# A change to a kernel

A Trainium2 kernel in raw Bass. Each change is traced through the code before it is run; then its result is given, and at the end why.

## The inputs

From the reference program:

~~~python
D_MODEL = 1024
BATCH = 1
SEQ = 512
DEPTH = 1
HEAD_DIM = 64
SB_HEADS = 8
SA_HEADS = 8
SA_KV_HEADS = 2
IDX_HEADS = 8
IDX_DIM = 32
TOPK_MAX = 256
Q_BLOCK = 128
D_FF = 4 * D_MODEL
EPS = 1e-6
SB_W = SB_HEADS * HEAD_DIM
SA_QW = SA_HEADS * HEAD_DIM
SA_KVW = SA_KV_HEADS * HEAD_DIM
IDX_QW = IDX_HEADS * IDX_DIM
SPLIT_SIZES = (SB_W, SB_W, SB_W, SA_QW, SA_KVW, SA_KVW, IDX_QW, IDX_DIM, IDX_HEADS, D_MODEL, D_MODEL)
PROJ_W = SB_W * 3 + SA_QW + 2 * SA_KVW + IDX_QW + IDX_DIM + IDX_HEADS + 2 * D_MODEL
kernel_name = "hybrid_stickbreak_dsa_gated_block"
_drawn_inputs = setup_inputs
def setup_inputs(seed: int = 0) -> dict:
    key = jax.random.key(seed)
    ks = jax.random.split(key, 16)
    L = DEPTH
    def nrm(k, shape, fan_in):
        return jax.random.normal(k, shape, jnp.float32) * (fan_in ** -0.5)
    def gain(k, shape):
        return 1.0 + 0.02 * jax.random.normal(k, shape, jnp.float32)
    return {
        "x": jax.random.normal(ks[0], (BATCH, SEQ, D_MODEL), jnp.float32),
        "norm_mix": gain(ks[1], (L, D_MODEL)),
        "w_in": nrm(ks[2], (L, D_MODEL, PROJ_W), D_MODEL),
        "q_norm_sb": gain(ks[3], (L, HEAD_DIM)),
        "k_norm_sb": gain(ks[4], (L, HEAD_DIM)),
        "q_norm_sa": gain(ks[5], (L, HEAD_DIM)),
        "k_norm_sa": gain(ks[6], (L, HEAD_DIM)),
        "w_branch_sb": nrm(ks[7], (L, SB_W, D_MODEL), SB_W),
        "w_branch_sa": nrm(ks[8], (L, SA_QW, D_MODEL), SA_QW),
        "w_out": nrm(ks[9], (L, D_MODEL, D_MODEL), D_MODEL),
        "norm_mlp": gain(ks[10], (L, D_MODEL)),
        "w_ff1": nrm(ks[11], (L, D_MODEL, D_FF), D_MODEL),
        "w_ff2": nrm(ks[12], (L, D_FF, D_MODEL), D_FF),
    }
def setup_inputs(seed=0):
    import zlib
    import numpy as np
    out = dict(_drawn_inputs(seed))
    spreads = {}
    factors = {'q_norm_sb': 8.0, 'k_norm_sb': 8.0, 'q_norm_sa': 8.0, 'k_norm_sa': 8.0, 'norm_mlp': 3.367}
    for name, (base, spread) in spreads.items():
        noise = np.random.default_rng([zlib.crc32(name.encode()), seed]).standard_normal(out[name].shape)
        drawn = base * np.exp(spread * noise) if base else spread * noise
        out[name] = __import__('jax').numpy.asarray(drawn.astype(out[name].dtype))
    for name, factor in factors.items():
        out[name] = (out[name] * factor).astype(out[name].dtype)
    return out
~~~

## The kernel

This version passes the check below. Parts that the changes do not touch are left out, as marked.

~~~python
from contextlib import ExitStack
import concourse.bass as bass
from concourse import mybir
ALU = mybir.AluOpType
ACT = mybir.ActivationFunctionType
AX = mybir.AxisListType
F32 = mybir.dt.float32
F32R = mybir.dt.float32r
I32 = mybir.dt.int32
BF16 = mybir.dt.bfloat16
P = 128
S = 512
D = 1024
FF = 4 * D
TB = S // P
KD = D // P
HD = 64
SBH = 8
SAH, SAKV = 8, 2
GQ = SAH // SAKV
IXH, IXD = 8, 32
TOPK = min(256, S // 4)
EPS = 1e-6
MASKED = -1e30
TAKEN = -3e38
C_QSB, C_KSB, C_VSB, C_QSA, C_KVI = 0, 512, 1024, 1536, 2048
C_KW = 2560
C_GATE = 2600
RAW, CUT, SLAB = 4, 2, 2048
GROUPS = [C_KVI, C_QSB, C_KSB, C_QSA, C_VSB]
KVI, QSB, KSB, QSA, VSB = range(5)
SL_PROJ = 0
SL_GATE = SL_PROJ + 2 * len(GROUPS)
SL_BR = SL_GATE + 8
SL_OUT = SL_BR + 4
SL_FF = SL_OUT + 4
FG = 4
SL_END = SL_FF + 8 * FG
ZCOL = [0, 512, 1024, 896]
ZW = 1280
WARM = (8, 13)
def block_kernel(nc, x, norm_mix, w_in, q_norm_sb, k_norm_sb, q_norm_sa, k_norm_sa,
                 w_branch_sb, w_branch_sa, w_out, norm_mlp, w_ff1, w_ff2, out):
    ctx = ExitStack()
    with ctx:
        def sb(name, shape, dt, where=ctx):
            return where.enter_context(nc.sbuf_tensor(name, shape, dt))
        def sem(name):
            return ctx.enter_context(nc.semaphore(name))
        raw = sb("raw", [P, RAW, SLAB], F32)
        cut_hi = sb("cut_hi", [P, CUT, SLAB], F32R)
        cut_lo = sb("cut_lo", [P, CUT, SLAB], F32R)
        a_hi = sb("a_hi", [P, KD, S], F32R)
        a_lo = sb("a_lo", [P, KD, S], F32R)
        gates = sb("gates", [P, 16, S], F32)
        qz_sb = sb("qz_sb", [P, SBH, S], F32)
# ... lines 57 to 97 left out
        def slot(j, n=1):
            return gates[:, j:j + n, :].rearrange("p a b -> p (a b)")
        x_tok = gates[:, 0:8, :].rearrange("p (m a) b -> p m (a b)", m=TB)
        xres = x_tok
        SQ = 8
        def rows_t(u):
            return slot((10 if u < 8 else 12) + u % 2)
# ... lines 105 to 107 left out
        qixT = [slot(3), slot(4)]
        kw_sb = slot(6)
        kz_ix = gates[:, 12:16, :]
# ... lines 111 to 114 left out
        MOFF = [0, 128, 384, 768]
        topmask = [topm[:, MOFF[b]:MOFF[b] + (b + 1) * P] for b in range(TB)]
# ... lines 117 to 122 left out
        ps = ctx.enter_context(nc.psum_tensor("ps", [P, 8 * S], F32))
        def bank(j, a=0, b=S):
            return ps[:, j * S + a:j * S + b]
# ... lines 126 to 129 left out
        hi_done, lo_done, half_done = sem("hi_done"), sem("lo_done"), sem("half_done")
# ... lines 131 to 136 left out
        proj_done, sq_done, ss_done, hr_done = sem("proj_done"), sem("sq_done"), sem("ss_done"), sem("hr_done")
        proj_out, tr_done, tr_out = sem("proj_out"), sem("tr_done"), sem("tr_out")
        kix_done, kix_out, kix_rep, wT_done, w_ready = sem("kix_done"), sem("kix_out"), sem("kix_rep"), sem("wT_done"), sem("w_ready")
        rel_done, relu_done, score_done, causal_done, mask_ready, kix_zero, q_zero = sem("rel_done"), sem("relu_done"), sem("score_done"), sem("causal_done"), sem("mask_ready"), sem("kix_zero"), sem("q_zero")
# ... lines 141 to 153 left out
        def rows(w, r0, nk, c0, nc_):
            return w[r0:r0 + nk * P, c0:c0 + nc_].rearrange("(k p) c -> p k c", p=P)
        x_d = x[0]
        win, wsb, wsa, wout, wf1, wf2 = w_in[0], w_branch_sb[0], w_branch_sa[0], w_out[0], w_ff1[0], w_ff2[0]
        def slab_source(i):
# ... lines 159 to 163 left out
            if i < SL_OUT:
# ... lines 165 to 168 left out
                return [(64 * g, 64, 4, wsa[256 * g:256 * g + 256, c0:c0 + 512].rearrange("(r d) c -> d r c", d=HD))
                        for g in range(SAKV)]
            if i < SL_FF:
                n, half = divmod(i - SL_OUT, 2)
                return [(0, P, 4, rows(wout, half * 512, 4, n * 512, 512))]
            g, j = divmod(i - SL_FF, 8)
            if j < 4:
                return [(0, P, 8, rows(wf1, 0, 8, 1024 * g + 256 * j, 256))]
            n, half = divmod(j - 4, 2)
            return [(0, P, 4, rows(wf2, 1024 * g + half * 512, 4, n * 512, 512))]
        def slab_arrived(i):
            n = sum(len(slab_source(j)) for j in range(i % RAW, i + 1, RAW))
            return raw_in[i % RAW], 16 * n
        def slab_used(i):
            if i < SL_GATE:
                g, half = divmod(i - SL_PROJ, 2)
                return (proj_done, 4 * g + 4) if half or g == 0 else (half_done, g)
            if i < SL_BR:
                return gate_done, 2 * (i - SL_GATE) + 2
            if i < SL_OUT:
                return br_done, 4 * (i - SL_BR) + 4
            if i < SL_FF:
                n, half = divmod(i - SL_OUT, 2)
                return (wo_done, 4 * n + 4) if half or n == 1 else (half_done, len(GROUPS))
            g, j = divmod(i - SL_FF, 8)
            if j < 4:
                return f1_done, 8 * g + 2 * j + 2
            n, half = divmod(j - 4, 2)
            return (f2_done, 8 * g + 4 * n + 4) if half else (half_done, len(GROUPS) + 2 * g + n + 1)
        def cut_slot(i, part, k, nk):
            w = SLAB // nk
            slab = part[:, i % CUT, :]
            if i == SL_FF:
                slab = cut3_hi if part is cut_hi else cut3_lo
            return slab[:, k * w:(k + 1) * w]
        def act_cut(i):
            nc.scalar.wait_ge(*slab_arrived(i))
            if i >= CUT and i != SL_FF:
                nc.scalar.wait_ge(*slab_used(i - CUT))
            nc.scalar.activation(cut_slot(i, cut_hi, 0, 1), raw[:, i % RAW, :], ACT.Copy).then_inc(hi_done, 1)
        def dve_cut(i):
            nc.vector.wait_ge(hi_done, i + 1)
            nc.vector.tensor_tensor(cut_slot(i, cut_lo, 0, 1), raw[:, i % RAW, :], cut_slot(i, cut_hi, 0, 1).bitcast(F32),
                                    ALU.subtract).then_inc(lo_done, 1)
        def stationary_weights(i, k, nk, col, dst, rhs_hi, rhs_lo, start, stop):
            w_hi = cut_slot(i, cut_hi, k, nk)[:, col:col + P]
            w_lo = cut_slot(i, cut_lo, k, nk)[:, col:col + P]
            nc.tensor.matmul(dst, w_hi, rhs_hi, start=start, stop=False)
            nc.tensor.matmul(dst, w_hi, rhs_lo, start=False, stop=False)
            return nc.tensor.matmul(dst, w_lo, rhs_hi, start=False, stop=stop)
        def moving_weights(i, k, dst, l_hi, l_lo, start, stop):
            w_hi, w_lo = cut_slot(i, cut_hi, k, 4), cut_slot(i, cut_lo, k, 4)
            nc.tensor.matmul(dst, l_hi, w_hi, start=start, stop=False)
            nc.tensor.matmul(dst, l_hi, w_lo, start=False, stop=False)
            return nc.tensor.matmul(dst, l_lo, w_hi, start=False, stop=stop)
        def sa_head(n):
            r, g = divmod(n % 8, SAKV)
            return GQ * g + r
        block = ctx.enter_context(nc.Block())
        @block.sync
        def _(sp):
            def load(i):
                if i >= RAW:
                    sp.wait_ge(lo_done, i - RAW + 1)
                for p0, np_, nk, src in slab_source(i):
                    dst = raw[p0:p0 + np_, i % RAW, :].rearrange("p (k c) -> p k c", k=nk)
                    sp.dma_start(dst, src).then_inc(raw_in[i % RAW], 16)
            sp.dma_start(x_tok[:, 0, :], x_d[0:P, :]).then_inc(x_in[0], 16)
            sp.dma_start(gain_rows[0:8, :], norm_mix[0].rearrange("(a b) -> a b", b=P)).then_inc(gains_in, 16)
# ... lines 238 to 251 left out
            for q in range(4):
                sp.dma_start(kz_ix[32 * q:32 * q + 32, q, :], kw_sb[0:IXD, :]).then_inc(kix_rep, 16)
            for i in range(6, SL_OUT + 4):
                load(i)
# ... lines 256 to 266 left out
        def _(pool):
            count = [0]
            def link(ins):
                count[0] += 1
                ins.then_inc(pool_self, 1)
                pool.wait_ge(pool_self, count[0])
            pool.memset(minus_half[:, :], -0.5)
            link(pool.memset(ident[:, :], 0.0))
            pool.affine_select(out=ident[:, :], in_=ident[:, :], compare_op=ALU.not_equal, fill=1.0, base=0,
                               pattern=[[-1, P]], channel_multiplier=1).then_inc(ident_done, 1)
            pool.memset(const_f[:, 0, :], -1.0)
            pool.memset(const_f[:, 1, :], -1.0)
            link(pool.memset(const_f[:, 2, :], 0.0))
            pool.affine_select(out=const_f[:, 0, :], in_=const_f[:, 0, :], compare_op=ALU.is_ge, fill=0.0, base=0,
                               pattern=[[-1, P]], channel_multiplier=1)
            pool.affine_select(out=const_f[:, 2, :], in_=const_f[:, 2, :], compare_op=ALU.is_gt, fill=MASKED, base=0,
                               pattern=[[1, P]], channel_multiplier=-1).then_inc(const_made, 1)
            def rows_rsqrt(m):
                pool.wait_ge(row_sq, m + 1)
                link(pool.tensor_scalar(row_ms[:, m:m + 1], row_ss[:, m:m + 1], 1.0 / D, EPS, ALU.mult, ALU.add))
                pool.tensor_tensor(row_r[:, m:m + 1], row_ms[:, m:m + 1], minus_half[:, 0:1],
                                   ALU.pow).then_inc(row_ready, 1)
            for m in range(TB):
                rows_rsqrt(m)
            n_norm = 0
            for g in range(4):
                if g == QSB:
                    for b in range(1, TB):
                        pool.wait_ge(score_done, 8 * b)
                        diag = topmask[b][:, b * P:(b + 1) * P]
                        pool.affine_select(out=diag, in_=diag, compare_op=ALU.is_ge, fill=MASKED, base=0,
                                           pattern=[[-1, P]], channel_multiplier=1).then_inc(causal_done, 1)
                nh = 2 if g == KVI else 8
                for m in range(TB):
                    if g == KVI and m == 2:
                        pool.memset(kz_ix, 0.0).then_inc(kix_zero, 1)
                        pool.memset(kz_sa[:, :, :], 0.0).then_inc(q_zero, 1)
                    pool.wait_ge(ss_done, n_norm + 1)
                    j = n_norm % 2
                    link(pool.tensor_scalar(head_ms[:, j, 0:nh], head_ss[:, j, 0:nh], 1.0 / HD, EPS, ALU.mult, ALU.add))
                    pool.tensor_tensor(head_r[:, j, 0:nh], head_ms[:, j, 0:nh], minus_half[:, 0:nh],
                                       ALU.pow).then_inc(hr_done, 1)
                    n_norm += 1
                if g == KVI:
                    pool.memset(qz_sb[:, :, :], 0.0).then_inc(q_zero, 1)
                if g == QSB:
                    link(pool.iota(dist_i, pattern=[[-1, S]], base=S - P, channel_multiplier=1))
                    pool.tensor_copy(dist[:, :], dist_i).then_inc(dist_done, 1)
                    link(pool.memset(topmask[0], 0.0))
                    pool.affine_select(out=topmask[0], in_=topmask[0], compare_op=ALU.is_ge, fill=MASKED, base=0,
                                       pattern=[[-1, P]], channel_multiplier=1).then_inc(mask0, 1)
            pool.wait_ge(z_done, 8)
            for n in range(32):
# ... lines 320 to 323 left out
                if n % 8 == 0:
                    if b:
                        pool.wait_ge(mask_ready, b)
                    link(pool.tensor_scalar(bias, dist[:, (3 - b) * P:S], -0.5, None, ALU.mult))
                    pool.tensor_tensor(bias, bias, topmask[b], ALU.add).then_inc(bias_done, 1)
                else:
                    pool.wait_ge(bias_done, n)
                    pool.tensor_scalar(bias, sa_bias[(n - 1) % 4][:, 0:w], 2.0 ** (sa_head(n - 1) - sa_head(n)), None,
                                       ALU.mult).then_inc(bias_done, 1)
            for f in range(8):
# ... lines 334 to 337 left out
            for c in range(FF // P):
                pool.wait_ge(f1_hi, c + 1)
                pool.tensor_tensor(a_lo[:, c % KD, :], ff_sq[c % 2], a_hi[:, c % KD, :].bitcast(F32),
                                   ALU.subtract).then_inc(f1_cut, 1)
        @block.scalar
        def _(act):
            A = nc.scalar.activation
            def norm_square(m, src, junk):
                A(junk, src, ACT.Square, accum_out=row_ss[:, m:m + 1]).then_inc(row_sq, 1)
            def norm_hi(u, dst):
                m, hf = divmod(u % 8, 2)
                act.wait_ge(nt_gained, u + 1)
                A(dst[:, 4 * hf:4 * hf + 4, m * P:(m + 1) * P],
                  rows_t(u).rearrange("p (a b) -> p a b", a=4), ACT.Copy).then_inc(nt_hi, 1)
            nc.scalar.preload_act_table_set("natural_log_exp_and_others")
            for m in range(TB):
# ... lines 354 to 357 left out
                if m == 0:
                    act.wait_ge(gain_t, 1)
                    A(gain[:, :], bank(7, 0, 20), ACT.Copy).then_inc(gain_ready, 1)
                    norm_hi(0, a_hi)
                    norm_hi(1, a_hi)
# ... lines 363 to 370 left out
            for j in (16, 18):
                A(gain[:, j:j + 1], gain[:, j:j + 1], ACT.Copy, scale=HD ** -0.5).then_inc(gain_ready, 1)
            act.wait_ge(kw_in, 16)
            A(kw_hi, kw_raw, ACT.Copy).then_inc(kw_hi_done, 1)
            def square(n):
                g, m = divmod(n, TB)
                act.wait_ge(proj_done, n + 1)
                if n >= 1:
                    act.wait_ge(ss_done, n)
                w = P if g == KVI else S
                A(slot(2)[:, 0:w], bank(m, 0, w), ACT.Square).then_inc(sq_done, 1)
            def turned(n):
# ... lines 383 to 385 left out
                if g == KVI:
# ... lines 387 to 389 left out
                    A(qixT[0][:, t], bank(b, P, 2 * P), ACT.Copy)
                    A(qixT[1][:, t], bank(b, 2 * P, 3 * P), ACT.Copy).then_inc(tr_out, 1)
                elif g == QSB:
                    for q in range(2):
                        p = slice(64 * q, 64 * q + 64)
                        ins = A(qz_sb[p, q::2, t], bank(b)[p, :].rearrange("p (a b) -> p a b", a=4), ACT.Copy,
                                scale=gain[p, 16:17])
                    ins.then_inc(tr_out, 1)
                else:
                    dst, gj = {KSB: (kT_sb, 17), QSA: (qT_sa, 18)}[g]
                    A(dst[:, :, t], bank(b).rearrange("p (a b) -> p a b", a=4), ACT.Copy,
                      scale=gain[:, gj:gj + 1]).then_inc(tr_out, 1)
            for g in range(5):
                if g == KVI:
                    for m in range(3):
                        square(m)
                else:
                    if g == QSB:
                        act.wait_ge(gain_ready, 3)
                        act.wait_ge(q_zero, 1)
                    if g == KSB:
                        act.wait_ge(q_zero, 2)
                    for m in range(TB):
                        turned(4 * (g - 1) + m)
                if g != QSB:
                    act_cut(2 * g + 2)
                if g == QSB:
                    act.wait_ge(wT_done, 1)
                    A(w_tok[:, :, :], bank(7, 0, TB * IXH).rearrange("p (a b) -> p a b", a=TB), ACT.Copy,
                      scale=IXH ** -0.5).then_inc(w_ready, 1)
                    for u in range(24):
                        w = (u // 8 + 2) * P
                        act.wait_ge(rel_done, u + 1)
                        if u >= 2:
                            act.wait_ge(score_done, u - 1)
                        A(rel[u % 2][:, 0:w], bank(6 + u % 2, 0, w), ACT.Relu, scale=IXD ** -0.5).then_inc(relu_done, 1)
                        if u == 7:
                            act_cut(2 * g + 2)
                if g < 4:
                    for m in range(3 if g == KVI else 0, TB):
                        square(4 * g + m)
                act_cut(2 * g + 3)
            def zset(h):
                return ps[:, 3 * (h % 2) * S:3 * (h % 2) * S + ZW]
            def log_part(h):
                act.wait_ge(z_done, h + 1)
                if h >= 2:
                    act.wait_ge(tri_done, h - 1)
                buf = lg[:, h % 2, :]
                A(buf, zset(h), ACT.Abs).then_inc(act_self, 1)
                act.wait_ge(act_self, 2 * h + 1)
                A(buf, buf, ACT.Exp, scale=-1.0).then_inc(act_self, 1)
                act.wait_ge(act_self, 2 * h + 2)
                A(buf, buf, ACT.Ln, bias=1.0).then_inc(ln_done, 1)
            def gate_out(f):
                act.wait_ge(gate_done, f + 1)
                A(gates[:, f, :], bank(7), ACT.Exp, scale=-1.0).then_inc(gate_exp, 1)
            glns = [0]
            def gate_sigmoid(f):
                act.wait_ge(gate_exp, f + 1)
                A(gates[:, f, :], gates[:, f, :], ACT.Ln, bias=1.0).then_inc(gate_ln, 1)
                glns[0] += 1
                act.wait_ge(gate_ln, glns[0])
                A(gates[:, f, :], gates[:, f, :], ACT.Exp, scale=-1.0).then_inc(gsb_ready if f < 8 else gsa_ready, 1)
            log_part(0)
            for h in range(SBH):
                if h % 2 == 0 and h:
                    act_cut(SL_GATE + 1 + h // 2)
                if h < 7:
                    log_part(h + 1)
# ... lines 460 to 464 left out
            for n in range(32 + 2):
                if n < 32:
                    w, j = (n // 8 + 1) * P, n % 4
                    act.wait_ge(smax_done, n + 1)
                    A(sa_s[j][:, 0:w], sa_s[j][:, 0:w], ACT.Exp, bias=snmax[:, j:j + 1], scale=-1.0,
                      accum_out=sum_p[:, j:j + 1]).then_inc(p_done, 1)
                if n >= 2:
                    q = n - 2
                    b, u = q // 8, q // 4
                    act.wait_ge(pt_done, q + 1)
                    if u >= 2:
                        act.wait_ge(pv_done, u - 1)
                    A(pT[u % 2][:, q % 2, 0:b + 1, q % 4 // 2, :],
                      bank(2 + q % 2, 0, (b + 1) * P).rearrange("p (a b) -> p a b", b=P), ACT.Copy).then_inc(pt_out, 1)
                    if q % 4 == 3 and q < 31:
                        gate_out(8 + q // 4)
                if n % 8 == 4 and n < 32:
                    act_cut(SL_GATE + 5 + n // 8)
                if n % 4 == 1 and n < 32:
                    gate_sigmoid(n // 4)
                if n % 4 == 3 and n >= 7:
                    gate_sigmoid(7 + n // 4)
            act.wait_ge(pv_done, 8)
            act.wait_ge(pt_out, 32)
            act.wait_ge(osb_out, 4)
            for c in range(8):
                if c == 4:
                    act.wait_ge(osa_out, 8)
                A(b_hi[:, c, :], (oT_sb if c < 4 else qT_sa)[:, c % 4, :], ACT.Copy).then_inc(o_hi, 1)
            gate_out(15)
            gate_sigmoid(15)
            act_cut(SL_BR + 1)
            for q in range(4):
                if q < 4:
                    act_cut(SL_BR + 2 + q)
                if q % 2:
                    for j in range(4):
                        f = 4 * (q // 2) + j
                        act.wait_ge(mg_sum, f + 1)
                        A(a_hi[:, f, :], gates[:, f, :], ACT.Copy).then_inc(mg_hi, 1)
            act_cut(SL_OUT + 2)
            act_cut(SL_OUT + 3)
            act_cut(SL_FF)
            for m in range(TB + 1):
                if m < TB:
# ... lines 510 to 516 left out
            def ff1_hidden(c):
                act.wait_ge(f1_done, c + 1)
                A(ff_relu[c % 2], bank(6 + c % 2), ACT.Relu).then_inc(f1_relu, 1)
                act.wait_ge(f1_sq, c + 1)
                A(a_hi[:, c % KD, :], ff_sq[c % 2], ACT.Copy).then_inc(f1_hi, 1)
            for g in range(FG):
                for j in range(8):
# ... lines 524 to 530 left out
        def _(dve):
            count = [0]
            def link(ins):
                count[0] += 1
                ins.then_inc(dve_self, 1)
                dve.wait_ge(dve_self, count[0])
            V = nc.vector
# ... lines 538 to 543 left out
            def norm_scale(m, dst, src):
                dve.wait_ge(row_ready, m + 1)
                V.tensor_scalar(dst, src, row_r[:, m:m + 1], None, ALU.mult).then_inc(row_scaled, 1)
            def norm_gain(u, g0):
                hf = u % 2
                dve.wait_ge(nt_done, u + 1)
                if u >= 2:
                    dve.wait_ge(nt_cut, u - 1)
                V.tensor_tensor(rows_t(u).rearrange("p (a b) -> p a b", a=4),
                                bank(4 + u % 2).rearrange("p (a b) -> p a b", a=4),
                                gain[:, g0 + 4 * hf:g0 + 4 * hf + 4].unsqueeze(2).to_broadcast([P, 4, P]),
                                ALU.mult).then_inc(nt_gained, 1)
            def norm_lo(u, hi, lo):
                m, hf = divmod(u % 8, 2)
                at = (slice(None), slice(4 * hf, 4 * hf + 4), slice(m * P, (m + 1) * P))
                dve.wait_ge(nt_hi, u + 1)
                V.tensor_tensor(lo[at], rows_t(u).rearrange("p (a b) -> p a b", a=4), hi[at].bitcast(F32),
                                ALU.subtract).then_inc(nt_cut, 1)
            def norm_block(m, g0, hi, lo):
                for u in (2 * m, 2 * m + 1):
                    norm_gain(u, g0)
                for u in (2 * m, 2 * m + 1):
                    norm_lo(u, hi, lo)
# ... lines 567 to 576 left out
            dve.wait_ge(kw_hi_done, 1)
            V.tensor_tensor(kw_lo, kw_raw, kw_hi.bitcast(F32), ALU.subtract).then_inc(kw_cut, 1)
            def topk_steps():
                for b in range(1, TB):
                    dve.wait_ge(causal_done, b)
                    for r in range(TOPK // 8):
                        link(V.max(best8[:, :], topmask[b]))
                        link(V.match_replace(out=topmask[b], in_to_replace=best8[:, :], in_values=topmask[b],
                                             imm_value=TAKEN))
                        yield
                    V.tensor_scalar(topmask[b], topmask[b], TAKEN * 0.5, MASKED, ALU.is_gt, ALU.mult).then_inc(mask_ready, 1)
                    yield
            steps = topk_steps()
            def topk(n):
                for _ in range(n):
                    next(steps, None)
            def head_sums(n):
                g, m = divmod(n, TB)
                nh = 2 if g == KVI else 8
                dve.wait_ge(sq_done, n + 1)
                if n >= 2:
                    dve.wait_ge(hr_done, n - 1)
                V.tensor_reduce(head_ss[:, n % 2, 0:nh], slot(2)[:, 0:nh * HD].rearrange("p (h d) -> p h d", d=HD),
                                AX.X, ALU.add).then_inc(ss_done, 1)
            def head_scaled(n):
                g, m = divmod(n, TB)
                nh = 2 if g == KVI else 8
                if n >= 2:
                    dve.wait_ge(tr_done, n - 1)
                dve.wait_ge(hr_done, n + 1)
                r = head_r[:, n % 2, 0:nh]
                if g == KVI:
                    V.tensor_copy(v_sa[:, m, :], bank(m, P, 2 * P))
                    V.tensor_copy(tok[n % 2][:, P:3 * P], bank(m, 2 * P, 4 * P))
                if g == QSA:
                    V.tensor_tensor(tok[n % 2].rearrange("p (r g d) -> p g r d", g=2, d=HD),
                                    bank(m).rearrange("p (g r d) -> p g r d", g=2, d=HD),
                                    r.rearrange("p (g r) -> p g r", g=2).unsqueeze(3).to_broadcast([P, 2, 4, HD]),
                                    ALU.mult).then_inc(proj_out, 1)
                else:
                    V.tensor_tensor(tok[n % 2][:, 0:nh * HD].rearrange("p (h d) -> p h d", d=HD),
                                    bank(m, 0, nh * HD).rearrange("p (h d) -> p h d", d=HD),
                                    r.unsqueeze(2).to_broadcast([P, nh, HD]), ALU.mult).then_inc(proj_out, 1)
            for g in range(5):
                if g == KVI:
                    head_sums(0)
                    head_scaled(0)
                    head_sums(1)
                    head_scaled(1)
                    head_sums(2)
                if g != QSB:
                    dve_cut(2 * g + 2)
                if g == QSB:
                    dve.wait_ge(w_ready, 1)
                    for u in range(24):
                        b, h = u // 8 + 1, u % 8
                        dve.wait_ge(relu_done, u + 1)
                        src, wgt = rel[u % 2][:, 0:(b + 1) * P], w_tok[:, b, h:h + 1]
                        if h == 0:
                            V.tensor_scalar(topmask[b], src, wgt, None, ALU.mult).then_inc(score_done, 1)
                        else:
                            dve.wait_ge(score_done, u)
                            V.scalar_tensor_tensor(out=topmask[b], in0=src, scalar=wgt, in1=topmask[b],
                                                   op0=ALU.mult, op1=ALU.add).then_inc(score_done, 1)
                        if u == 7:
                            dve_cut(2 * g + 2)
                if g < 4:
                    if g == KVI:
                        dve.wait_ge(kix_done, 1)
                        V.tensor_copy(kw_sb[0:40, :], bank(6)[0:40, :]).then_inc(kix_out, 1)
                    for m in range(2 if g == KVI else 0, TB):
                        if g != KVI or m == 3:
                            head_sums(4 * g + m)
                        if g >= KSB:
                            topk(1)
                        head_scaled(4 * g + m)
                else:
                    for m in range(TB):
                        dve.wait_ge(proj_done, 16 + m + 1)
                        V.tensor_copy(v_sb[:, m, :], bank(m)).then_inc(proj_out, 1)
                        topk(1)
                dve_cut(2 * g + 3)
                if g in (KSB, QSA):
                    topk(4)
            def zset(h):
                return ps[:, 3 * (h % 2) * S:3 * (h % 2) * S + ZW]
            def softplus(h):
                buf = lg[:, h % 2, :]
                dve.wait_ge(ln_done, h + 1)
                link(V.scalar_tensor_tensor(out=buf, in0=zset(h), scalar=0.0, in1=buf, op0=ALU.max, op1=ALU.add))
                if h >= 1:
                    dve.wait_ge(tri_done, h)
                link(V.tensor_copy(sp_hi[:, :], buf))
                V.tensor_tensor(sp_lo[:, :], buf, sp_hi[:, :].bitcast(F32), ALU.subtract).then_inc(sp_done, 1)
            def sa_values_out(u):
                b, rp = divmod(u, 2)
                dve.wait_ge(pv_done, u + 1)
                V.tensor_copy(qT_sa[:, 2 * rp:2 * rp + 2, b * P:(b + 1) * P],
                              bank(4 + u % 2, 0, 2 * P).rearrange("p (a b) -> p a b", a=2)).then_inc(osa_out, 1)
            def sa_logits(n):
                w, j = (n // 8 + 1) * P, n % 4
                dve.wait_ge(s_done, n + 1)
                dve.wait_ge(bias_done, n + 1)
                dve.wait_ge(tri_done, 7 if n < 2 else 8)
                if n >= 4:
                    dve.wait_ge(pt_done, n - 3)
                V.tensor_tensor_reduce(out=sa_s[j][:, 0:w], in0=bank(n % 2, 0, w), in1=sa_bias[j][:, 0:w],
                                       scale=-1.0, scalar=3.0e38, op0=ALU.add, op1=ALU.min,
                                       accum_out=snmax[:, j:j + 1]).then_inc(smax_done, 1)
            def pair_out(c):
                dve.wait_ge(av_done, c + 1)
                V.tensor_copy(oT_sb[:, c, :], bank(6)).then_inc(osb_out, 1)
            for h in range(SBH):
                softplus(h)
                if h % 2 == 0 and h:
                    dve_cut(SL_GATE + 1 + h // 2)
                topk(2 if h == 0 else 3)
                if h % 2 == 0 and h:
                    pair_out(h // 2 - 1)
            sa_logits(0)
            sa_logits(1)
            pair_out(3)
            for n in range(2, 32 + 2):
                if n < 32:
                    sa_logits(n)
                q = n - 2
                w, j = (q // 8 + 1) * P, q % 4
                dve.wait_ge(p_done, q + 1)
                link(V.reciprocal(rcp_l[:, j:j + 1], sum_p[:, j:j + 1]))
                V.tensor_scalar(sa_s[j][:, 0:w], sa_s[j][:, 0:w], rcp_l[:, j:j + 1], None, ALU.mult).then_inc(pn_done, 1)
                topk(0 if n < 8 else 1 if n < 20 else 60)
                if n % 8 == 5 and n < 32:
                    dve_cut(SL_GATE + 5 + n // 8)
                if n >= 8 and n % 4 == 0:
                    sa_values_out(n // 4 - 2)
            sa_values_out(7)
            for c in range(8):
                dve.wait_ge(o_hi, c + 1)
                V.tensor_tensor(b_lo[:, c, :], (oT_sb if c < 4 else qT_sa)[:, c % 4, :],
                                b_hi[:, c, :].bitcast(F32), ALU.subtract).then_inc(o_cut, 1)
            dve_cut(SL_BR + 1)
            for q in range(4):
                dve_cut(SL_BR + 2 + q)
                dve.wait_ge(*((gsb_ready, 8) if q % 2 == 0 else (gsa_ready, 4 * (q // 2) + 4)))
                for j in range(4):
                    f = 8 * (q % 2) + 4 * (q // 2) + j
                    dve.wait_ge(br_done, 4 * q + j + 1)
                    V.tensor_tensor(gates[:, f, :], bank(4 * (q % 2) + j), gates[:, f, :], ALU.mult).then_inc(br_out, 1)
                if q % 2:
                    for j in range(4):
                        f = 4 * (q // 2) + j
                        dve.wait_ge(mg_hi, f + 1)
                        V.tensor_tensor(a_lo[:, f, :], gates[:, f, :], a_hi[:, f, :].bitcast(F32),
                                        ALU.subtract).then_inc(mg_cut, 1)
            dve.wait_ge(x2_in, 16)
            def add_to_x(n, m):
                part = xres[:, m, n * 512:(n + 1) * 512]
                return V.tensor_tensor(part, bank(m), part, ALU.add)
            dve_cut(SL_OUT + 2)
            for m in range(TB):
                dve.wait_ge(wo_done, m + 1)
                add_to_x(0, m).then_inc(wo_out, 1)
            dve_cut(SL_OUT + 3)
            dve_cut(SL_FF)
            for m in range(TB + 1):
                if m < TB:
# ... lines 743 to 748 left out
            def ff1_square(c):
                dve.wait_ge(f1_relu, c + 1)
                if c >= 2:
                    dve.wait_ge(f1_cut, c - 1)
                V.scalar_tensor_tensor(out=ff_sq[c % 2], in0=bank(6 + c % 2), scalar=0.0, in1=ff_relu[c % 2],
                                       op0=ALU.max, op1=ALU.mult).then_inc(f1_sq, 1)
            for g in range(FG):
                for j in range(8):
# ... lines 757 to 765 left out
                    if i + 2 < SL_END:
                        dve_cut(i + 2)
        @block.tensor
        def _(pe):
            T = nc.tensor
            def norm_turn(m, src):
                pe.wait_ge(row_scaled, m + 1)
                for hf in range(2):
                    u = 2 * m + hf
                    if u >= 2:
                        pe.wait_ge(nt_gained, u - 1)
                    for k in range(4):
                        t = T.transpose(bank(4 + u % 2, k * P, (k + 1) * P),
                                        src[:, (4 * hf + k) * P:(4 * hf + k + 1) * P], ident[:, :])
                    t.then_inc(nt_done, 1)
            def keep_warm(n):
                for _ in range(n):
                    T.matmul(bank(6), ident_b, cold_b[:, :], start=True, stop=True)
            pe.wait_ge(const_cut, 1)
            keep_warm(WARM[0])
            pe.wait_ge(ident_done, 1)
            pe.wait_ge(gains_in, 96)
            T.transpose(bank(7, 0, 20), gain_rows[:, :], ident[0:20, 0:20]).then_inc(gain_t, 1)
            def slab_ready(i):
                pe.wait_ge(lo_done, i + 1)
            def project_part(g, half, m):
                for k in range(4):
                    kk, t = 4 * half + k, slice(m * P, (m + 1) * P)
                    mm = moving_weights(SL_PROJ + 2 * g + half, k, bank(m), a_hi[:, kk, t], a_lo[:, kk, t],
                                        start=(kk == 0), stop=(kk == 7))
                return mm
            def project(g, half):
                slab_ready(SL_PROJ + 2 * g + half)
                for m in range(TB):
                    if half == 0:
                        pe.wait_ge(proj_out, 4 * (g - 1) + m + 1)
                    mm = project_part(g, half, m)
                    if half == 1:
                        mm.then_inc(proj_done, 1)
                    elif m == TB - 1:
                        mm.then_inc(half_done, 1)
                    if half == 0:
                        turn(4 * (g - 1) + m)
            def turn(n):
                g, m = divmod(n, TB)
                pe.wait_ge(proj_out, n + 1)
                if n >= 2:
                    pe.wait_ge(tr_out, n - 1)
                for k in range(3 if g == KVI else 4):
                    t = T.transpose(bank(4 + n % 2, k * P, (k + 1) * P), tok[n % 2][:, k * P:(k + 1) * P], ident[:, :])
                t.then_inc(tr_done, 1)
            norm_turn(0, x_tok[:, 0, :])
            keep_warm(WARM[1])
            norm_turn(1, x_tok[:, 1, :])
            for m in range(TB):
                pe.wait_ge(nt_cut, 2 * m + 2)
                if m == 0:
                    slab_ready(0)
                project_part(KVI, 0, m)
                if m == 0:
                    slab_ready(1)
                if m == 1:
                    norm_turn(2, x_tok[:, 2, :])
                project_part(KVI, 1, m).then_inc(proj_done, 1)
                if m == 1:
                    norm_turn(3, x_tok[:, 3, :])
            pe.wait_ge(kw_cut, 1)
            for k in range(KD):
                T.matmul(bank(6)[0:40, :], kw_hi[:, k, :], a_hi[:, k, :], start=(k == 0), stop=False)
                T.matmul(bank(6)[0:40, :], kw_hi[:, k, :], a_lo[:, k, :], start=False, stop=False)
                mm = T.matmul(bank(6)[0:40, :], kw_lo[:, k, :], a_hi[:, k, :], start=False, stop=(k == KD - 1))
            mm.then_inc(kix_done, 1)
            def indexer():
                pe.wait_ge(kix_out, 1)
                for m in range(TB):
                    t = T.transpose(bank(7, m * IXH, (m + 1) * IXH), kw_sb[32:40, m * P:(m + 1) * P], ident[32:40, 32:40])
                t.then_inc(wT_done, 1)
                pe.wait_ge(tr_out, 4)
                pe.wait_ge(kix_rep, 64)
                pe.wait_ge(w_ready, 1)
                for u in range(24):
                    b, h = u // 8 + 1, u % 8
                    if u >= 2:
                        pe.wait_ge(relu_done, u - 1)
                    T.matmul(bank(6 + u % 2, 0, (b + 1) * P), qixT[h // 4][:, b * P:(b + 1) * P],
                             kz_ix[:, h % 4, 0:(b + 1) * P], start=True, stop=True).then_inc(rel_done, 1)
            for g in range(1, 5):
                project(g, 0)
                if g == QSB:
                    indexer()
                project(g, 1)
            def zt(h, i, t0=None):
                t0 = i if t0 is None else t0
                a = 3 * (h % 2) * S + ZCOL[i]
                return ps[:, a + (t0 - i) * P:a + (4 - i) * P]
            def logits(h):
                c = h // 2
                if h >= 2:
                    pe.wait_ge(a_done, h - 1)
                for i in range(4):
                    T.matmul(zt(h, i), kT_sb[:, c, i * P:(i + 1) * P], qz_sb[:, h, i * P:S],
                             start=(i != 3), stop=False, skip_group_check=True)
                    mm = T.matmul(zt(h, i)[:, 0:P], ident_b, mask_b, start=False, stop=False, skip_group_check=True)
                mm.then_inc(z_done, 1)
            def sum_later(h):
                pe.wait_ge(sp_done, h + 1)
                for i in range(4):
                    for j in range(i, 4):
                        a = ZCOL[j]
                        if j == 3:
                            mm = T.matmul(zt(h, i, j), tri_f if i == j else ones_f, lg[:, h % 2, a:a + P],
                                          start=False, stop=True, skip_group_check=True)
                            continue
                        for part in (sp_hi, sp_lo):
                            mm = T.matmul(zt(h, i, j), tri_r if i == j else ones_r, part[:, a:a + (4 - j) * P],
                                          start=False, stop=False, skip_group_check=True)
                mm.then_inc(tri_done, 1)
            def weighted_values(c):
                pe.wait_ge(a_done, 2 * c + 2)
                if c >= 1:
                    pe.wait_ge(osb_out, c)
                for i in range(4):
                    for h in (2 * c, 2 * c + 1):
                        p0 = 64 * (h % 2)
                        mm = T.matmul(bank(6, i * P, S)[p0:p0 + 64, :], v_sb[:, i, h * HD:(h + 1) * HD],
                                      weights[h % 2][:, ZCOL[i]:ZCOL[i] + (4 - i) * P], start=(i == 0), stop=(i == 3),
                                      skip_group_check=True)
                mm.then_inc(av_done, 1)
            def gate(f, k0=0, k1=KD):
                i = SL_GATE + f // 2
                if k0 == 0:
                    slab_ready(i)
                    if f >= 1:
                        pe.wait_ge(gate_exp, f)
                for k in range(k0, k1):
                    mm = stationary_weights(i, k, KD, (f % 2) * P, bank(7), a_hi[:, k, :], a_lo[:, k, :],
                                            start=(k == 0), stop=(k == KD - 1))
                if k1 == KD:
                    mm.then_inc(gate_done, 1)
            def sa_scores(n):
                b = n // 8
                r, g = divmod(n % 8, SAKV)
                if n >= 2:
                    pe.wait_ge(smax_done, n - 1)
                T.matmul(bank(n % 2, 0, (b + 1) * P), qT_sa[:, r, b * P:(b + 1) * P],
                         kz_sa[:, g, 0:(b + 1) * P], start=True, stop=True).then_inc(s_done, 1)
            pe.wait_ge(const_cut, 1)
            pe.wait_ge(tr_out, 16)
            pe.wait_ge(proj_out, 20)
            pe.wait_ge(score_done, 24)
            logits(0)
            for h in range(SBH):
# ... lines 918 to 928 left out
            def sa_turn(n):
                b = n // 8
                pe.wait_ge(pn_done, n + 1)
                if n >= 2:
                    pe.wait_ge(pt_out, n - 1)
                for i in range(b + 1):
                    t = T.transpose(bank(2 + n % 2, i * P, (i + 1) * P), sa_s[n % 4][:, i * P:(i + 1) * P], ident[:, :])
                t.then_inc(pt_done, 1)
            def sa_values(u):
                b = u // 2
                pe.wait_ge(pt_out, 4 * u + 4)
                if u >= 2:
                    pe.wait_ge(osa_out, u - 1)
                for i in range(b + 1):
                    for g in range(SAKV):
                        mm = T.matmul(bank(4 + u % 2, 0, 2 * P)[64 * g:64 * g + 64, :], v_sa[:, i, 64 * g:64 * g + 64],
                                      pT[u % 2][:, g, i], start=(i == 0), stop=(i == b))
                mm.then_inc(pv_done, 1)
# ... lines 947 to 959 left out
            for q in range(4):
                i = SL_BR + q
                slab_ready(i)
                for j in range(4):
# ... lines 964 to 973 left out
                    mm.then_inc(br_done, 1)
            def out_part(n, half, m):
                for k in range(4):
                    kk, t = 4 * half + k, slice(m * P, (m + 1) * P)
                    if n == 0 and m == 0:
                        pe.wait_ge(mg_cut, kk + 1)
                    mm = moving_weights(SL_OUT + 2 * n + half, k, bank(m), a_hi[:, kk, t], a_lo[:, kk, t],
                                        start=(kk == 0), stop=(kk == 7))
                return mm
# ... lines 983 to 1001 left out
            def ff1_part(c, t0, t1):
                for k in range(KD):
                    mm = stationary_weights(SL_FF + 8 * (c // 8) + c % 8 // 2, k, KD, (c % 2) * P,
                                            bank(6 + c % 2, t0, t1), b_hi[:, k, t0:t1], b_lo[:, k, t0:t1],
                                            start=(k == 0), stop=(k == KD - 1))
                return mm
# ... lines 1008 to 1043 left out
_INS = ["x", "norm_mix", "w_in", "q_norm_sb", "k_norm_sb", "q_norm_sa", "k_norm_sa",
        "w_branch_sb", "w_branch_sa", "w_out", "norm_mlp", "w_ff1", "w_ff2"]
_OUTS = [((1, S, D), "float32")]
def kernel(**inputs):
# ... lines 1048 to 1053 left out
    for name in _INS:
        a = _np.ascontiguousarray(inputs[name])
        arrays[f"in_{name}_dram"] = a
        args.append(nc.dram_tensor(f"in_{name}_dram", a.shape, _mybir.dt.from_np(a.dtype), kind="ExternalInput").ap())
    for i, (shape, dtype) in enumerate(_OUTS):
        dt = _mybir.dt.from_np(_np.dtype(dtype))
        args.append(nc.dram_tensor(f"out_{i}_dram", shape, dt, kind="ExternalOutput").ap())
# ... lines 1061 to 1065 left out
~~~

## The check

Each version is built for the chip and then run in the instruction-level simulator with its race detector on. The run must end, and the outputs must be finite and agree with the reference within bounds. A version can fail by a data race, a semaphore race, a deadlock, NaN or inf, wrong values, a read of memory that it has not written, or a refusal by the build. The simulator fills memory that was never written with NaN and refuses most reads of bytes that still belong to an earlier tile.

## Change 1, to the kernel above

~~~diff
--- before.py
+++ after.py
@@ -38,7 +38,7 @@
 SL_END = SL_FF + 8 * FG
 ZCOL = [0, 512, 1024, 896]
 ZW = 1280
-WARM = (8, 13)
+WARM = (8, 27)
 def block_kernel(nc, x, norm_mix, w_in, q_norm_sb, k_norm_sb, q_norm_sa, k_norm_sa,
                  w_branch_sb, w_branch_sa, w_out, norm_mlp, w_ff1, w_ff2, out):
     ctx = ExitStack()
@@ -201,15 +201,22 @@
             if i == SL_FF:
                 slab = cut3_hi if part is cut_hi else cut3_lo
             return slab[:, k * w:(k + 1) * w]
-        def act_cut(i):
-            nc.scalar.wait_ge(*slab_arrived(i))
-            if i >= CUT and i != SL_FF:
-                nc.scalar.wait_ge(*slab_used(i - CUT))
-            nc.scalar.activation(cut_slot(i, cut_hi, 0, 1), raw[:, i % RAW, :], ACT.Copy).then_inc(hi_done, 1)
-        def dve_cut(i):
+        def act_cut(i, part=0, parts=1):
+            if part == 0:
+                nc.scalar.wait_ge(*slab_arrived(i))
+                if i >= CUT and i != SL_FF:
+                    nc.scalar.wait_ge(*slab_used(i - CUT))
+            w = SLAB // parts
+            cut = nc.scalar.activation(cut_slot(i, cut_hi, part, parts), raw[:, i % RAW, part * w:(part + 1) * w], ACT.Copy)
+            if part == parts - 1:
+                cut.then_inc(hi_done, 1)
+        def dve_cut(i, part=0, parts=1):
             nc.vector.wait_ge(hi_done, i + 1)
-            nc.vector.tensor_tensor(cut_slot(i, cut_lo, 0, 1), raw[:, i % RAW, :], cut_slot(i, cut_hi, 0, 1).bitcast(F32),
-                                    ALU.subtract).then_inc(lo_done, 1)
+            w = SLAB // parts
+            cut = nc.vector.tensor_tensor(cut_slot(i, cut_lo, part, parts), raw[:, i % RAW, part * w:(part + 1) * w],
+                                          cut_slot(i, cut_hi, part, parts).bitcast(F32), ALU.subtract)
+            if part == parts - 1:
+                cut.then_inc(lo_done, 1)
         def stationary_weights(i, k, nk, col, dst, rhs_hi, rhs_lo, start, stop):
             w_hi = cut_slot(i, cut_hi, k, nk)[:, col:col + P]
             w_lo = cut_slot(i, cut_lo, k, nk)[:, col:col + P]
@@ -423,10 +430,12 @@
                         if u >= 2:
                             act.wait_ge(score_done, u - 1)
                         A(rel[u % 2][:, 0:w], bank(6 + u % 2, 0, w), ACT.Relu, scale=IXD ** -0.5).then_inc(relu_done, 1)
-                        if u == 7:
+                        if u == 1:
                             act_cut(2 * g + 2)
+                        if u % 6 == 5 and u < 18:
+                            square(4 * g + u // 6)
                 if g < 4:
-                    for m in range(3 if g == KVI else 0, TB):
+                    for m in range(3 if g in (KVI, QSB) else 0, TB):
                         square(4 * g + m)
                 act_cut(2 * g + 3)
             def zset(h):
@@ -478,8 +487,8 @@
                       bank(2 + q % 2, 0, (b + 1) * P).rearrange("p (a b) -> p a b", b=P), ACT.Copy).then_inc(pt_out, 1)
                     if q % 4 == 3 and q < 31:
                         gate_out(8 + q // 4)
-                if n % 8 == 4 and n < 32:
-                    act_cut(SL_GATE + 5 + n // 8)
+                if n % 8 in (2, 4) and n < 32:
+                    act_cut(SL_GATE + 5 + n // 8, n % 8 // 2 - 1, 2)
                 if n % 4 == 1 and n < 32:
                     gate_sigmoid(n // 4)
                 if n % 4 == 3 and n >= 7:
@@ -638,14 +647,18 @@
                             dve.wait_ge(score_done, u)
                             V.scalar_tensor_tensor(out=topmask[b], in0=src, scalar=wgt, in1=topmask[b],
                                                    op0=ALU.mult, op1=ALU.add).then_inc(score_done, 1)
-                        if u == 7:
+                        if u == 1:
                             dve_cut(2 * g + 2)
+                        if u % 6 == 5 and u < 18:
+                            head_sums(4 * g + u // 6)
+                            if u < 12:
+                                head_scaled(4 * g + u // 6)
                 if g < 4:
                     if g == KVI:
                         dve.wait_ge(kix_done, 1)
                         V.tensor_copy(kw_sb[0:40, :], bank(6)[0:40, :]).then_inc(kix_out, 1)
-                    for m in range(2 if g == KVI else 0, TB):
-                        if g != KVI or m == 3:
+                    for m in range(2 if g in (KVI, QSB) else 0, TB):
+                        if g > QSB or m == 3:
                             head_sums(4 * g + m)
                         if g >= KSB:
                             topk(1)
@@ -705,8 +718,8 @@
                 link(V.reciprocal(rcp_l[:, j:j + 1], sum_p[:, j:j + 1]))
                 V.tensor_scalar(sa_s[j][:, 0:w], sa_s[j][:, 0:w], rcp_l[:, j:j + 1], None, ALU.mult).then_inc(pn_done, 1)
                 topk(0 if n < 8 else 1 if n < 20 else 60)
-                if n % 8 == 5 and n < 32:
-                    dve_cut(SL_GATE + 5 + n // 8)
+                if n % 8 in (5, 6) and n < 32:
+                    dve_cut(SL_GATE + 5 + n // 8, n % 8 - 5, 2)
                 if n >= 8 and n % 4 == 0:
                     sa_values_out(n // 4 - 2)
             sa_values_out(7)
@@ -788,11 +801,14 @@
             T.transpose(bank(7, 0, 20), gain_rows[:, :], ident[0:20, 0:20]).then_inc(gain_t, 1)
             def slab_ready(i):
                 pe.wait_ge(lo_done, i + 1)
-            def project_part(g, half, m):
+            def project_part(g, half, m, between=None):
                 for k in range(4):
                     kk, t = 4 * half + k, slice(m * P, (m + 1) * P)
                     mm = moving_weights(SL_PROJ + 2 * g + half, k, bank(m), a_hi[:, kk, t], a_lo[:, kk, t],
                                         start=(kk == 0), stop=(kk == 7))
+                    if between is not None and k < 3:
+                        between(2 * k)
+                        between(2 * k + 1)
                 return mm
             def project(g, half):
                 slab_ready(SL_PROJ + 2 * g + half)
@@ -835,7 +851,7 @@
                 T.matmul(bank(6)[0:40, :], kw_hi[:, k, :], a_lo[:, k, :], start=False, stop=False)
                 mm = T.matmul(bank(6)[0:40, :], kw_lo[:, k, :], a_hi[:, k, :], start=False, stop=(k == KD - 1))
             mm.then_inc(kix_done, 1)
-            def indexer():
+            def index_weights():
                 pe.wait_ge(kix_out, 1)
                 for m in range(TB):
                     t = T.transpose(bank(7, m * IXH, (m + 1) * IXH), kw_sb[32:40, m * P:(m + 1) * P], ident[32:40, 32:40])
@@ -843,17 +859,21 @@
                 pe.wait_ge(tr_out, 4)
                 pe.wait_ge(kix_rep, 64)
                 pe.wait_ge(w_ready, 1)
-                for u in range(24):
-                    b, h = u // 8 + 1, u % 8
-                    if u >= 2:
-                        pe.wait_ge(relu_done, u - 1)
-                    T.matmul(bank(6 + u % 2, 0, (b + 1) * P), qixT[h // 4][:, b * P:(b + 1) * P],
-                             kz_ix[:, h % 4, 0:(b + 1) * P], start=True, stop=True).then_inc(rel_done, 1)
+            def index_logits(u):
+                b, h = u // 8 + 1, u % 8
+                if u >= 2:
+                    pe.wait_ge(relu_done, u - 1)
+                T.matmul(bank(6 + u % 2, 0, (b + 1) * P), qixT[h // 4][:, b * P:(b + 1) * P],
+                         kz_ix[:, h % 4, 0:(b + 1) * P], start=True, stop=True).then_inc(rel_done, 1)
             for g in range(1, 5):
                 project(g, 0)
                 if g == QSB:
-                    indexer()
-                project(g, 1)
+                    index_weights()
+                    slab_ready(3)
+                    for m in range(TB):
+                        project_part(g, 1, m, lambda o: index_logits(6 * m + o)).then_inc(proj_done, 1)
+                else:
+                    project(g, 1)
             def zt(h, i, t0=None):
                 t0 = i if t0 is None else t0
                 a = 3 * (h % 2) * S + ZCOL[i]
~~~

### Trace

1. Hunks in order.
 - `WARM = (8, 27)`: more dummy matmuls into bank 6.
 - `act_cut`/`dve_cut` gain `part, parts`: raw, cut_hi and cut_lo, with one increment of hi_done/lo_done on the last part.
 - ACT, QSB loop: `act_cut(4)` moves from u=7 to u=1; `square(4..6)` run at u=5, 11, 17 (slot(2), banks 0 to 2, sq_done). The trailing loop starts at m=3.
 - ACT, sparse loop: the cut is split over n%8 = 2 and 4.
 - DVE, QSB loop: `dve_cut(4)` moves to u=1; `head_sums(4..6)` run at u=5, 11, 17 and `head_scaled(4)`, `(5)` at u=5, 11 (head_ss, head_r, tok, hr_done, proj_out). The trailing loop starts at m=2.
 - DVE, sparse loop: the cut is split over n%8 = 5 and 6.
 - PE: `project_part` takes `between`; `indexer` becomes `index_weights` plus `index_logits(u)`, six per m inside the QSB second half (banks 0 to 3 with 6 and 7).
 - Pool and SP are not touched.

2. WARM. `keep_warm(WARM[1])` writes bank 6 with start and stop set. The next printed user of bank 6 is the kix group on the same queue, whose first matmul has `start=(k == 0)`. The Trainium skill (PSUM page) states that matmuls start and complete in program order, so 14 more of them only add time.

3. Cut helpers with default arguments. `parts=1` gives w = 2048 and `cut_slot(i, cut_hi, 0, 1)`, the whole slab; `part == parts - 1` holds, so the increment remains. All unsplit callers are unchanged.

4. `act_cut(4)` at u=1. Its waits are slab 4's arrival and `slab_used(2)`, which is `(half_done, 1)`. PE posts that at the end of `project(1, 0)`, before any index logit. Slab 4 goes to cut slot 0, while the interleaved second half reads slab 3 in slot 1. `dve_cut(4)` waits hi_done 5, which ACT posts right after relu u=1. No cycle here; loads 4 and 5 sit in lines 238 to 251, left out.

5. PE interleave. For m=0, `between` runs after k=0, 1, 2 with o = 0..5, so u = 0..5; m=1 gives 6..11, m=2 12..17, m=3 18..23. That covers all 24. `index_logits(5)` waits relu_done 4, then k=3 finishes bank 0 and raises proj_done to 5. The lambda is called immediately in its own trip, so the value of m is right. The accumulation group in bank m and the index groups in banks 6 and 7 do not share a bank, so the first-matmul clear in one bank leaves the other alone.

6. `square(4)` on ACT at u=5. Waits: proj_done 5 and ss_done 4. The first needs PE past u=5, which needs relu_done 4; ACT has already issued relu u=0..5 by then. The second comes from `head_sums(3)` in the KVI phase (m=3, `g > QSB or m == 3`). Both can be met, and sq_done becomes 5.

7. `head_sums(4)` on DVE at u=5. DVE has just issued the score for u=5, so score_done counts u=0..5, that is 6. `head_sums(4)` waits sq_done 5 and, n being at least 2, `hr_done` 3. Pool's KVI norms provide 4. ss_done becomes 5.

8. `head_scaled(4)` immediately follows, as 5 < 12. Its waits are `tr_done` 3 and `dve.wait_ge(hr_done, n + 1)`, which is 5. PE has turned 0..3 in `project(1, 0)`, so tr_done is 4. Who posts the fifth hr_done, and can it come before score 6?

9. The printed poster is Pool: `pool.tensor_tensor(head_r[:, j, 0:nh], ... ALU.pow).then_inc(hr_done, 1)`, one per norm. The loop is `for g in range(4)`, and KVI (g=0) gives four. At g=1, `if g == QSB:` comes before the m loop and runs
 `for b in range(1, TB): pool.wait_ge(score_done, 8 * b)`
 followed by the causal select. Pool therefore passes score_done 8, then 16, then 24, before its fifth norm is issued. Pool's instruction stream is in order, so the norm cannot pass these waits.

10. Values at the block: DVE waits hr_done >= 5 with hr_done = 4, and score_done = 6. The scores that would take it to 8 are u=6 and u=7, later on the same DVE queue. Pool waits score_done >= 8. Neither wait can be met: DVE waits for Pool's norm 4, and Pool waits for DVE's score 7.

11. Could another engine break it? ACT does relu u=6 (score_done 5) and u=7 (score_done 6), then waits score_done 7 at u=8. PE issues u=6 to u=9 (u=9 waits relu_done 8), then waits relu_done 9 at u=10. Neither posts score_done or hr_done; score_done is raised only by the DVE loop's two branches. Before the change DVE did all 24 scores first and only then `head_scaled(4)`, so score_done reached 24 and Pool was released; the move removes that order. Nothing about timing enters: each of these waits is fixed by queue order.

12. Remaining places, briefly.
 - ACT's split at n%8 = 2 and 4: the part-0 call waits for arrival and slab_used; part 1 follows in queue order and raises hi_done. DVE's parts at n%8 = 5 and 6 wait hi_done and write both halves, widths 1024.
 - The gate order on PE for those slabs lies in lines 947 to 959 and 918 to 928, partly left out.
 - The later `head_sums(5)` and `head_scaled(5)` would need hr_done 6, before score 16: the same cycle again, never reached.
 - The trailing loops cover m=3 for squares, `head_sums(7)`, and `head_scaled(6)`, `(7)`, so no index is missed or doubled.

13. Weighing. Before u=5 nothing printed shows an unordered access: banks 0, 6 and 7 are separately guarded, and slot(2) is guarded by ss_done. The aliases of `rel` and `tok` are in left-out lines and cannot be judged. The fault that is certain on every schedule is the DVE–Pool cycle over hr_done and score_done, in the query-projection phase. Forecast: all the engines in the cycle stop and the run does not end.

Verdict before the run: it deadlocks (chance of passing: 2 in 100).

### Result

The version deadlocked.

~~~text
DeadlockException: Deadlock detected!
simulate(): machine quiescent with 44 timeline(s) still parked — deadlock:
  core 0 I-1526: parked on SemWait { wait: SyncWait { sync_type: semaphore, id: 135, ant_name: Some("hr_done"), wait_mode: sem_ge_imm, wait_value: Some(5), wait_reg: None }, receive_overhead_ns: 7 }
  core 0 I-256: parked on SemWait { wait: SyncWait { sync_type: semaphore, id: 146, ant_name: Some("score_done"), wait_mode: sem_ge_imm, wait_value: Some(8), wait_reg: None }, receive_overhead_ns: 8 }
  core 0 I-2949: parked on SemWait { wait: SyncWait { sync_type: semaphore, id: 145, ant_name: Some("relu_done"), wait_mode: sem_ge_imm, wait_value: Some(9), wait_reg: None }, receive_overhead_ns: 29 }
~~~

## Trying a fix

Steps 8 to 10 found this cycle. I-1526 is `head_scaled(4)` on DVE waiting for `hr_done` 5, and I-256 is Pool waiting for `score_done` 8 ahead of its fifth norm. I-2949 is PE's `index_logits(10)` on `relu_done` 9, a follower as in step 11. Pool has to alternate norms with causal selects.

~~~diff
--- before.py
+++ after.py
@@ -298,10 +298,4 @@
             n_norm = 0
             for g in range(4):
-                if g == QSB:
-                    for b in range(1, TB):
-                        pool.wait_ge(score_done, 8 * b)
-                        diag = topmask[b][:, b * P:(b + 1) * P]
-                        pool.affine_select(out=diag, in_=diag, compare_op=ALU.is_ge, fill=MASKED, base=0,
-                                           pattern=[[-1, P]], channel_multiplier=1).then_inc(causal_done, 1)
                 nh = 2 if g == KVI else 8
                 for m in range(TB):
@@ -315,4 +309,10 @@
                                        ALU.pow).then_inc(hr_done, 1)
                     n_norm += 1
+                    if g == QSB and m + 1 < TB:
+                        b = m + 1
+                        pool.wait_ge(score_done, 8 * b)
+                        diag = topmask[b][:, b * P:(b + 1) * P]
+                        pool.affine_select(out=diag, in_=diag, compare_op=ALU.is_ge, fill=MASKED, base=0,
+                                           pattern=[[-1, P]], channel_multiplier=1).then_inc(causal_done, 1)
                 if g == KVI:
                     pool.memset(qz_sb[:, :, :], 0.0).then_inc(q_zero, 1)
~~~

Pool now runs norm 4, select 1, norm 5, select 2, norm 6, select 3, norm 7. Their waits are `ss_done` 5, `score_done` 8, `ss_done` 6, `score_done` 16, `ss_done` 7, `score_done` 24 and `ss_done` 8, the order in which DVE posts them. The counts of `hr_done` and `causal_done` stay the same, and `dist_i` is still written after all scores. The remaining risk is an alias of `tok` or `rel` in left-out lines, which the deadlock would have hidden. Chance of passing: 87 in 100.

The patched version passed the check.

The run ended and the outputs agreed, so the cycle over `hr_done` and `score_done` is gone; the patched version was not run on a chip. The patch cures the fault and keeps every line of the change. It gives up only Pool's running the three selects without a norm between them, and DVE posts the answering counts in that same order. The alias risk named in the forecast was a guess at left-out lines; no race was reported.

## Why change 1 failed

The deciding rule comes from the code: each engine's stream meets its waits in order, so an increment that stands behind a wait is not posted until that wait is met. Here each of the two waits stood ahead of the increments that the other needed. Before the change, DVE issued all 24 scores ahead of any query-group `head_scaled`. Pool could therefore pass all three `score_done` waits before its fifth norm was needed.

A chip would hang too (not run); the Trainium skill's page on debugging hangs names unsatisfiable semaphore waits as a usual cause.

The trace in hindsight. The forecast was right, by the true cause. Steps 8 to 10 decided it, and step 11 held as well. The message shows the waited values; the reached counts, 4 for `hr_done` and 6 for `score_done`, come from the code.

Step 12 is false in one part: "The later `head_sums(5)` and `head_scaled(5)` would need hr_done 6". `head_sums(5)` waits for `hr_done` 4 (`n - 1`); only `head_scaled(5)` waits for 6.

The doubts about gate order, the loads of slabs 4 and 5 and the aliases of `rel` and `tok` rested on left-out lines. The patched version keeps the changed lines that they concern and passed, so the simulator found no fault in those places.

To carry over. When work on one queue is moved ahead of that queue's own later increments, check the engine that answers its wait: list every wait standing before the answering increment there, and test whether any needs, directly or through another queue, the increments just postponed.
